# Mixer output projection reordered tile by tile, with the weight-slab rings of the output projection and the early second-FFN pairs rearranged

A Trainium2 kernel in raw Bass, reviewed for correctness before it was run.

## The reference

~~~python
import jax, jax.numpy as jnp
from jax import lax
import numpy as np
D_MODEL = 1024
BATCH = 1
SEQ = 128
DEPTH = 1
DEC_BATCH = 1
DEC_SEQ = 512
PAST_LEN = 128
GRID_W = 64
N_FOUR_GROUPS = 4
FOUR_GROUP = 128
FOUR_W = N_FOUR_GROUPS * FOUR_GROUP
N_HEADS = 4
HEAD_K = 128
HEAD_V = 128
HGRN_K_W = N_HEADS * HEAD_K
HGRN_V_W = N_HEADS * HEAD_V
D_FF = 2816
CHUNK = 32
N_MOD = 9
EPS = 1e-6
IN_COLS = FOUR_W + 3 * HGRN_K_W + 2 * HGRN_V_W + 2 * D_MODEL
kernel_name = "hybrid_fnet_hgrn2_macaron_diffusion_step"
def rms_norm(x, gain):
    xf = x.astype(jnp.float32)
    y = xf * lax.rsqrt(jnp.mean(xf * xf, axis=-1, keepdims=True) + EPS)
    return (y * gain.astype(jnp.float32)).astype(x.dtype)
def swiglu(h, w_in, w_out):
    g, u = jnp.split(h @ w_in, 2, axis=-1)
    return (jax.nn.silu(g) * u) @ w_out
def fourier_mix(u, rows):
    B, L, _ = u.shape
    uf = u.astype(jnp.float32)
    if rows is None:
        uf = uf.reshape(B, L, N_FOUR_GROUPS, FOUR_GROUP)
        y = jnp.fft.fftn(uf, axes=(1, 3), norm="ortho").real
    else:
        uf = uf.reshape(B, rows, GRID_W, N_FOUR_GROUPS, FOUR_GROUP)
        y = jnp.fft.fftn(uf, axes=(1, 2, 4), norm="ortho").real
    return y.reshape(B, L, FOUR_W).astype(u.dtype)
def _to_chunks(a):
    B, L, H, E = a.shape
    return a.reshape(B, L // CHUNK, CHUNK, H, E).transpose(1, 0, 3, 2, 4)
def hgrn2_scan(q, f, v, s0):
    B, L, H, _ = q.shape
    log_f = jnp.log(f)
    k = 1.0 - f
    tril = jnp.tril(jnp.ones((CHUNK, CHUNK), dtype=bool))[:, :, None]
    def step(S, inp):
        qc, lfc, kc, vc = inp
        b = jnp.cumsum(lfc, axis=2)
        diff = b[:, :, :, None, :] - b[:, :, None, :, :]
        decay = jnp.where(tril, jnp.exp(jnp.where(tril, diff, 0.0)), 0.0)
        A = jnp.sum(qc[:, :, :, None, :] * kc[:, :, None, :, :] * decay, axis=-1)
        o = (jnp.einsum('bhts,bhsv->bhtv', A, vc)
             + jnp.einsum('bhtk,bhkv->bhtv', qc * jnp.exp(b), S))
        b_last = b[:, :, -1:, :]
        S = (jnp.exp(b_last[:, :, 0, :])[..., None] * S
             + jnp.einsum('bhsk,bhsv->bhkv', kc * jnp.exp(b_last - b), vc))
        return S, o
    s_final, o = lax.scan(step, s0, (_to_chunks(q), _to_chunks(log_f), _to_chunks(k), _to_chunks(v)))
    o = o.transpose(1, 0, 3, 2, 4).reshape(B, L, H, v.shape[-1])
    return o, s_final
def mixer(h, w_in, w_four, hgrn_gain, w_hgrn, w_out, lb, s0_f, s0_b, rows):
    B, L, _ = h.shape
    splits = [int(s) for s in np.cumsum([FOUR_W, HGRN_K_W, HGRN_K_W, HGRN_K_W, HGRN_V_W, HGRN_V_W, D_MODEL])]
    u, q, zf, zb, i, g, ga, gb = jnp.split(h @ w_in, splits, axis=-1)
    branch_a = fourier_mix(u, rows) @ w_four
    qh = jax.nn.silu(q.astype(jnp.float32)).reshape(B, L, N_HEADS, HEAD_K)
    vh = i.astype(jnp.float32).reshape(B, L, N_HEADS, HEAD_V)
    f_f = (lb[0] + (1.0 - lb[0]) * jax.nn.sigmoid(zf.astype(jnp.float32))).reshape(B, L, N_HEADS, HEAD_K)
    f_b = (lb[1] + (1.0 - lb[1]) * jax.nn.sigmoid(zb.astype(jnp.float32))).reshape(B, L, N_HEADS, HEAD_K)
    o_f, s_f = hgrn2_scan(qh, f_f, vh, s0_f)
    o_b, s_b = hgrn2_scan(jnp.flip(qh, 1), jnp.flip(f_b, 1), jnp.flip(vh, 1), s0_b)
    o = o_f + jnp.flip(o_b, 1)
    o = o * lax.rsqrt(jnp.mean(o * o, axis=-1, keepdims=True) + EPS)
    o = o.reshape(B, L, HGRN_V_W) * hgrn_gain.astype(jnp.float32) * jax.nn.silu(g.astype(jnp.float32))
    branch_b = o.astype(h.dtype) @ w_hgrn
    merged = jax.nn.sigmoid(ga) * branch_a + jax.nn.sigmoid(gb) * branch_b
    return merged @ w_out, s_f, s_b
def trunk_layer(x, cond, w_mod, b_mod, norm_pre, norm_post, ffn_w_in, ffn_w_out,
                w_in, w_four, hgrn_gain, w_hgrn, w_out, lb, s0_f, s0_b, rows):
    mod = (jax.nn.silu(cond) @ w_mod + b_mod)[:, None, :]
    sh1, sc1, g1, sh2, sc2, g2, sh3, sc3, g3 = jnp.split(mod, N_MOD, axis=-1)
    h = rms_norm(x, norm_pre[0]) * (1.0 + sc1) + sh1
    x = x + 0.5 * g1 * rms_norm(swiglu(h, ffn_w_in[0], ffn_w_out[0]), norm_post[0])
    h = rms_norm(x, norm_pre[1]) * (1.0 + sc2) + sh2
    m, s_f, s_b = mixer(h, w_in, w_four, hgrn_gain, w_hgrn, w_out, lb, s0_f, s0_b, rows)
    x = x + g2 * rms_norm(m, norm_post[1])
    h = rms_norm(x, norm_pre[2]) * (1.0 + sc3) + sh3
    x = x + 0.5 * g3 * rms_norm(swiglu(h, ffn_w_in[1], ffn_w_out[1]), norm_post[2])
    return x, s_f, s_b
def setup_inputs(seed: int = 0) -> dict:
    key = jax.random.key(seed)
    ks = jax.random.split(key, 17)
    n = jax.random.normal
    f32 = jnp.float32
    return {
        "x_prompt": n(ks[0], (BATCH, SEQ, D_MODEL), f32),
        "x_sample": n(ks[1], (DEC_BATCH, DEC_SEQ, D_MODEL), f32),
        "state_hgrn": 0.5 * n(ks[2], (DEC_BATCH, DEPTH, 2, N_HEADS, HEAD_K, HEAD_V), f32),
        "c": n(ks[3], (DEC_BATCH, D_MODEL), f32),
        "c_ctx": n(ks[4], (D_MODEL,), f32),
        "w_mod": 0.5 * D_MODEL ** -0.5 * n(ks[5], (DEPTH, D_MODEL, N_MOD * D_MODEL), f32),
        "b_mod": 0.01 * n(ks[6], (DEPTH, N_MOD * D_MODEL), f32),
        "norm_pre": 1.0 + 0.05 * n(ks[7], (DEPTH, 3, D_MODEL), f32),
        "norm_post": 1.0 + 0.05 * n(ks[8], (DEPTH, 3, D_MODEL), f32),
        "ffn_w_in": D_MODEL ** -0.5 * n(ks[9], (DEPTH, 2, D_MODEL, 2 * D_FF), f32),
        "ffn_w_out": D_FF ** -0.5 * n(ks[10], (DEPTH, 2, D_FF, D_MODEL), f32),
        "w_in": D_MODEL ** -0.5 * n(ks[11], (DEPTH, D_MODEL, IN_COLS), f32),
        "w_four": FOUR_W ** -0.5 * n(ks[12], (DEPTH, FOUR_W, D_MODEL), f32),
        "hgrn_gain": 1.0 + 0.05 * n(ks[13], (DEPTH, HGRN_V_W), f32),
        "w_hgrn": HGRN_V_W ** -0.5 * n(ks[14], (DEPTH, HGRN_V_W, D_MODEL), f32),
        "w_out": D_MODEL ** -0.5 * n(ks[15], (DEPTH, D_MODEL, D_MODEL), f32),
        "lb_logits": 0.5 * n(ks[16], (DEPTH + 1, 2, HGRN_K_W), f32),
    }
def reference(x_prompt, x_sample, state_hgrn, c, c_ctx, w_mod, b_mod, norm_pre, norm_post,
              ffn_w_in, ffn_w_out, w_in, w_four, hgrn_gain, w_hgrn, w_out, lb_logits):
    lb_all = jnp.cumsum(jax.nn.softmax(lb_logits.astype(jnp.float32), axis=0), axis=0)
    rows = x_sample.shape[1] // GRID_W
    y_prompt = x_prompt
    zero_state = jnp.zeros((x_prompt.shape[0], N_HEADS, HEAD_K, HEAD_V), jnp.float32)
    layer_states = []
    for l in range(DEPTH):
        y_prompt, s_f, s_b = trunk_layer(
            y_prompt, c_ctx[None, :], w_mod[l], b_mod[l], norm_pre[l], norm_post[l],
            ffn_w_in[l], ffn_w_out[l], w_in[l], w_four[l], hgrn_gain[l], w_hgrn[l], w_out[l],
            lb_all[l], zero_state, zero_state, None)
        layer_states.append(jnp.stack([s_f, s_b], axis=1))
    new_state_hgrn = jnp.stack(layer_states, axis=1).astype(x_prompt.dtype)
    y_sample = x_sample
    for l in range(DEPTH):
        y_sample, _, _ = trunk_layer(
            y_sample, c, w_mod[l], b_mod[l], norm_pre[l], norm_post[l],
            ffn_w_in[l], ffn_w_out[l], w_in[l], w_four[l], hgrn_gain[l], w_hgrn[l], w_out[l],
            lb_all[l], state_hgrn[:, l, 0].astype(jnp.float32), state_hgrn[:, l, 1].astype(jnp.float32), rows)
    return (y_prompt, y_sample, new_state_hgrn)
_drawn_inputs = setup_inputs
def setup_inputs(seed=0):
    import zlib
    import numpy as np
    out = dict(_drawn_inputs(seed))
    spreads = {}
    factors = {'state_hgrn': 8.0, 'norm_post': 3.451, 'hgrn_gain': 6.248}
    for name, (base, spread) in spreads.items():
        noise = np.random.default_rng([zlib.crc32(name.encode()), seed]).standard_normal(out[name].shape)
        drawn = base * np.exp(spread * noise) if base else spread * noise
        out[name] = __import__('jax').numpy.asarray(drawn.astype(out[name].dtype))
    for name, factor in factors.items():
        out[name] = (out[name] * factor).astype(out[name].dtype)
    return out
~~~

## The kernel before

This version passed the check below.

Parts that the change does not touch are left out, as marked.

~~~python
import concourse.bass as bass
from concourse import mybir
P = 128
D = 1024
KT = D // P
CTX, LAT = 128, 512
T = CTX + LAT
HALF = T // 2
QT = T // 4
NCH = T // P
DFF = 2816
FT = DFF // P
NH = 4
NMOD = 9
EPS = 1e-6
TB = T * 4
WIDE = 512
W_IN_Q, W_IN_ZF, W_IN_ZB, W_IN_V, W_IN_G, W_IN_GA, W_IN_GB = 512, 1024, 1536, 2048, 2560, 3072, 4096
fp32 = mybir.dt.float32
fp32r = mybir.dt.float32r
u8 = mybir.dt.uint8
ACT = mybir.ActivationFunctionType
ALU = mybir.AluOpType
GROUP = ((0, 1, 2), (3, 4))
G_COLS = ((0, 384), (384, 640))
EARLY_PAIRS = 4
KEEP = [6, 7, 8, 9, 10]
STAGES = [
    ("in0", 2 * FT, [0, 1, 2], False),
    ("out0A", FT, [2, 0, 1, 3], False), ("out0B", FT, [1, 4, 5, 2, 0], False),
    ("vuA", 8, [2, 0, 1] + KEEP, False), ("vuB", 8, [2, 0, 1] + KEEP, True),
    ("heads", 4 * NH, [2, 0, 1], False),
    ("merge", 3 * KT, [0, 1, 2], False),
    ("woA", KT, [0, 1, 2] + KEEP, False), ("woB", KT, [0, 1, 2] + KEEP, True),
    ("in1A", 2 * EARLY_PAIRS, [0, 1, 2] + KEEP, False), ("in1B", 2 * EARLY_PAIRS, [0, 1, 2] + KEEP, True),
    ("in1", 2 * (FT - EARLY_PAIRS), [0, 1, 2], False),
    ("out1A", FT, [0, 1, 2, 3], False), ("out1B", FT, [2, 4, 5, 0, 1], False),
]
EARLY_GATES = 3
MERGE = [(kind, n) for n in range(EARLY_GATES) for kind in ("ga", "gb")]
MERGE += [("br", n) for n in range(EARLY_GATES)]
MERGE += [(kind, n) for n in range(EARLY_GATES, KT) for kind in ("ga", "gb", "br")]
MOD_EARLY = 4
MOD_LATE = NMOD * D // 512 - MOD_EARLY
MOD_LATE_FREE = MOD_LATE
KEYS = [(0, 0), (0, 1), (0, 2), (0, 3), (1, 0), (1, 2), (1, 3), (1, 4)]
HB = 33
NLAT = 8 * HB
NF = NLAT + CTX
def plan():
    base, buf, free, order, need, fresh = {}, [], [], [], [], []
    held, landed = {}, {}
    for name, count, ring, again in STAGES:
        base[name] = len(buf)
        for n in range(count):
            i = len(buf)
            s = ring[n % len(ring)]
            buf.append(s)
            if again:
                free.append(None)
                order.append(order[i - count])
                need.append(None)
            else:
                free.append(held.get(s, -1))
                order.append(len(fresh))
                fresh.append(i)
                two_loads = name[:2] in ("vu", "wo") or name[:3] == "out" or (name == "merge" and MERGE[n][0] == "br")
                landed[s] = landed.get(s, 0) + (32 if two_loads else 16)
                need.append(landed[s])
            held[s] = i
    base["end"] = len(buf)
    half = FT // 2
    for f in ("0", "1"):
        free[base[f"out{f}A"] + 3] = base[f"out{f}A"] - 1
        free[base[f"out{f}B"] + 1] = base[f"out{f}A"] + half + 5
        free[base[f"out{f}B"] + 2] = base[f"out{f}A"] + half + 9
    for n, k in enumerate((11, 14, 17, 21, 21)):
        free[base["vuA"] + 3 + n] = base["out0B"] + half + k // 2
    branch = base["merge"] + MERGE.index(("br", 3))
    for n, after in enumerate((branch, branch, branch, base["woA"] - 1, base["woA"] - 1)):
        free[base["woA"] + 3 + n] = after
    for n, after in enumerate((base["woA"] - 1, base["woA"] - 1) + (base["in1A"] - 1,) * 3):
        free[base["in1A"] + 3 + n] = after
    return base, buf, free, order, need, fresh
def hybrid_step_kernel(nc, x_prompt, x_sample, state_hgrn, c, c_ctx, w_mod, b_mod, norm_pre, norm_post,
                       ffn_w_in, ffn_w_out, w_in, w_four, hgrn_gain, w_hgrn, w_out, lb_logits,
                       t_const, t_dft, t_mask, y_prompt, y_sample, new_state):
    BASE, BUF, FREE, ORDER, NEED, FRESH = plan()
    top = [(nc.sbuf_base + 31) // 32 * 32]
    def place(name, shape, dtype, at=None):
        size = mybir.dt.size(dtype)
        for n in shape[1:]:
            size *= n
        if at is None:
            at = top[0]
            top[0] = (at + size + 31) // 32 * 32
        return nc.alloc_sbuf_tensor_at(name, shape, dtype, offset=at)
    XTOK = place("XTOK", [P, NCH, D], fp32)
# ... lines 99 to 101 left out
    YB = place("YB", [P, KT, T], fp32, at=h_at)
# ... lines 103 to 108 left out
    TT = [place(f"TT{s}", [P, T], fp32) for s in (0, 1)]
# ... lines 110 to 113 left out
    SEL = place("SEL", [P, 4, P], fp32)
    RQ = place("RQ", [P, QT], fp32)
    VA = place("VA", [P, 120], fp32)
    VB = place("VB", [P, 36], fp32)
    MV = place("MV", [P, NMOD * KT, 2], fp32)
    Avec = place("Avec", [P, 3, KT, 2], fp32)
    Gvec = place("Gvec", [P, 3, KT, 2], fp32)
    LB = place("LB", [P, 5, 8], fp32)
    mask = place("mask", [P, 7, P], u8)
    ST = place("ST", [P, 8, NCH], fp32)
# ... lines 124 to 132 left out
    FIXED = [slab_buffer(f"W{s}", slab_at[s]) for s in range(3)]
    FIXED.append(slab_buffer("W3", h_at + KT * TB, T))
    FIXED += [slab_buffer(f"W{s}", tile_at(n), T) for s, n in ((4, FT + 4), (5, FT + 12))]
    KEPT = {
# ... lines 137 to 143 left out
    W = []
    for name, count, _, _ in STAGES:
        W += [FIXED[s] if s < 6 else KEPT[name][s - 6] for s in BUF[len(W):len(W) + count]]
    JUNK = place("JUNK", [P, WIDE], fp32, at=tt2_at)
    GROW = place("GROW", [48, P], fp32, at=tt2_at)
    DFTS = place("DFTS", [P, 512], fp32, at=tt2_at)
    XH = place("XH", [P, KT, T], fp32, at=tile_at(0))
# ... lines 151 to 158 left out
    VT = place("VT", [P, NCH, WIDE], fp32, at=tile_at(0))
    UT = place("UT", [P, NCH, WIDE], fp32, at=tile_at(4))
    QD = place("QD", [P, 2, 2, T], fp32, at=tile_at(8))
    KD = place("KD", [P, 2, 2, T], fp32, at=tile_at(12))
    FD = place("FD", [P, 2, 2, T], fp32, at=tile_at(16))
    GT = place("GT", [P, NH, T], fp32, at=tile_at(20))
    AT = place("AT", [P, T], fp32, at=tile_at(24))
    KX = [place(f"KX{n}", [P, T], fp32, at=tile_at(25 + n)) for n in range(2)]
    OSQ = place("OSQ", [P, T], fp32, at=tile_at(27))
    KTOK = place("KTOK", [P, 8, P], fp32, at=tile_at(28))
    SV = place("SV", [P, 2, 4, P], fp32, at=tile_at(28) + 4096)
    SO = place("SO", [P, 2, P], fp32, at=tile_at(28) + 8192)
    vri_at = tile_at(28) + 9216
    VRI = place("VRI", [P, 2, NF], fp32, at=vri_at)
    YF = place("YF", [P, NH, T], fp32, at=vri_at + 2 * TB)
    dft_at = vri_at + 6 * TB
    DFTL = place("DFTL", [P, 8, 512], fp32, at=dft_at)
    SGA = [place(f"SGA{n}", [P, T], fp32, at=tile_at(4 + n)) for n in range(EARLY_GATES)]
    SGB = [place(f"SGB{n}", [P, T], fp32, at=at) for n, at in enumerate((tile_at(7), vri_at, vri_at + TB))]
# ... lines 178 to 181 left out
    Olo = [place(f"Olo{g}", [P, T], fp32r, at=tile_at(n)) for g, n in enumerate((28, 29, 30, 17))]
    MGhi = place("MGhi", [P, KT, T], fp32r, at=tile_at(0))
    MGlo = place("MGlo", [P, KT, T], fp32r, at=tile_at(8))
    g_rows = nc.dram_tensor("g_rows", [48, P], fp32, kind="Internal").ap()
    PP = [nc.alloc_psum_tensor(f"PP{n}", [P, 2, 512], fp32) for n in range(4)]
# ... lines 187 to 194 left out
    def two(ap):
        return ap.rearrange("p (a b) -> p a b", a=2)
    def tile_cols(t):
        return slice(t * P, (t + 1) * P)
    sems = {}
    def sem(name):
        if name not in sems:
            sems[name] = nc.alloc_semaphore(name)
        return sems[name]
    raw_full = [sem(f"raw_full{s}") for s in range(11)]
    hi_done, lo_done = sem("hi_done"), sem("lo_done")
    slab_done = sem("slab_done")
    AFTER_SLAB = ((4, 10, 16), (2, 3, 4))
    OUT_A, OUT_B = ("out0A", "woA", "out1A"), ("out0B", "woB", "out1B")
    def out_stage(b, grp):
        return (OUT_A, OUT_B)[grp][b]
    def out_slabs(b):
        return KT // 2 if b == 1 else FT // 2
    def y_bank(b, t, blk):
        if b == 1:
            return ((t, 3 + t) if t < 3 else (t + 3, t - 3))[blk]
        return ((4 + t, (7, 0, 1)[t]) if t < 3 else (t - 1, t + 1))[blk]
    def y_seq(b, t, blk):
        return b * 10 + (3 * blk + t if t < 3 else 6 + 2 * blk + t - 3)
    def y_need(b, t, blk):
        grp = int(t > 2)
        if t in (2, 4):
            return slab_done, BASE[out_stage(b, grp)] + (blk + 1) * out_slabs(b)
        return sem("y_done"), b * 6 + ((2 * blk + t) if t < 3 else 4 + blk) + 1
    def t_banks(b):
        return (2, 3) if b == 1 else (6, 7)
    def cond(t):
        return int(t > 0)
    def gains_of(t):
        return HL32[:, :, 3 * P:4 * P] if t == 0 else HL32[:, :, 4 * P:5 * P]
    def level_ap(tensor, hd, first, tokens, h):
        base = tensor[:, 0, hd % 2, first:first + tokens]
        return bass.AP(base.tensor, base.offset,
                       [[4 * T, P], [2 * h, tokens // (2 * h)], [2 * T + h, 2], [1, h]])
    def pair_of(hd, lev):
# ... lines 235 to 238 left out
    def _(sp):
# ... lines 240 to 253 left out
        def load(i, k0, kn, src):
            if FREE[i] >= 0:
                sp.wait_ge(slab_done, FREE[i] + 1)
            sp.dma_start(W[i][2][:, k0:k0 + kn, :], src).then_inc(raw_full[BUF[i]], 16)
        def load_wide(i, w, k, first_col):
            if FREE[i] >= 0:
                sp.wait_ge(slab_done, FREE[i] + 1)
            s = BUF[i]
            for kk in range(2):
# ... lines 263 to 272 left out
        def load_gains(b):
            sp.wait_ge(sem("g_out"), 16)
            sp.wait_ge(slab_done, BASE[OUT_A[b]])
            for cnd in range(2):
                src = bass.AP(g_rows.tensor, g_rows.offset + (16 * b + cnd) * P, [[0, P], [2 * P, KT], [1, P]])
# ... lines 278 to 342 left out
    def _(pool):
        for n, i in enumerate(FRESH):
# ... lines 345 to 347 left out
            for k in range(0, KT, step):
                m = nc.gpsimd.tensor_tensor(lo[:, k:k + step, :], full[:, k:k + step, :],
                                            hi[:, k:k + step, :].bitcast(fp32), ALU.subtract)
            m.then_inc(lo_done, 1)
    @block.tensor
    def _(pe):
        mm = nc.tensor.matmul
        def passes(i, hi, lo):
            return enumerate(((W[i][0], hi), (W[i][0], lo), (W[i][1], hi)))
        def slab_ready(i):
            pe.wait_ge(lo_done, ORDER[i] + 1)
        def slab(i, outs, x, spans, k_of=range(KT), lead=True, tail=True):
            for n, k in enumerate(k_of):
                hi, lo = x[n]
                for a, (w, src) in passes(i, hi, lo):
                    for out, (c0, c1) in zip(outs, spans):
                        m = mm(out[:, 0:c1 - c0], w[:, k, :], src[:, c0:c1],
                               start=lead and n == 0 and a == 0, stop=tail and n == len(x) - 1 and a == 2)
            return m
        SPAN2 = ((0, HALF), (HALF, T))
        def both(n):
            return PP[n][:, 0, :], PP[n][:, 1, :]
        h_tiles = [(Hhi[:, k, :], Hlo[:, k, :]) for k in range(KT)]
        def wide(i, hi, lo, k, tiles, bank_of, lead, tail, done=None):
            slab_ready(i)
            for t in tiles:
                out = quads(bank(bank_of(t)))
                for kk in range(2):
                    wh, wl = (w[:, 4 * kk:4 * kk + 4, :] for w in W[i][0:2])
                    xh, xl = hi[:, k + kk, tile_cols(t)], lo[:, k + kk, tile_cols(t)]
                    mm(out, xh, wh, start=lead and kk == 0, stop=False)
                    mm(out, xh, wl, start=False, stop=False)
                    m = mm(out, xl, wh, start=False, stop=tail and kk == 1)
                if tail and done and t != tiles[-1]:
                    m.then_inc(sem(done), 1)
            m.then_inc(slab_done, 1)
        def stat(src, pr, one):
            for q in range(4):
                m = mm(PP[pr][32 * q:32 * q + 32, 0, 0:QT], one[:, 0:32], src[:, q * QT:(q + 1) * QT],
                       start=True, stop=True)
            return m
        def spread(pr):
            for q in range(4):
                at = q % 2 * QT
                m = mm(PP[pr][:, q // 2, at:at + QT], SEL[:, q, :], RQ[:, :], start=True, stop=True)
            return m
        def transpose(out, in_):
            k = in_.shape[0]
# ... lines 396 to 400 left out
        pe.wait_ge(sem("ones_set"), 2)
        def mod_slab(w, i, first=False):
            for k in range(KT):
                q = k % 4
                m = mm(PP[3][32 * q:32 * q + 32, 0, :], S2[:, k, 30 - 2 * i:62 - 2 * i], w[:, k, :],
                       start=first and k < 4, stop=k >= 4, skip_group_check=not first)
            m.then_inc(sem("mod_mm"), 1)
        def early_mod(i):
# ... lines 409 to 437 left out
        fold_mod(0, modrow)
        def to_features(b, t):
            n = b * NCH + t
            pe.wait_ge(sem("x_hat"), n + 1)
            if t == 0:
                for done in ("y_ss", "y_g"):
                    pe.wait_ge(sem(done), y_seq(b, 0, 1) + 1)
            else:
                pe.wait_ge(sem("h_32"), n)
                pe.wait_ge(sem("h_32b"), n)
            for k in range(KT):
                m = transpose(bank(t_banks(b)[k // 4])[:, k % 4 * P:(k % 4 + 1) * P], YB[:, k, tile_cols(t)])
            m.then_inc(sem("x_T"), 1)
        def out_group(b, grp, hi, lo, ready):
            i = BASE[out_stage(b, grp)]
            n = out_slabs(b)
            for m in range(2 * n):
                blk, k = m // n, 2 * (m % n)
                if grp == 0 and blk == 0:
                    pe.wait_ge(sem(ready[0]), ready[1] + k + 2)
                if m % n == 0:
                    out_banks_free(b, grp, blk)
                wide(i + m, hi, lo, k, GROUP[grp], lambda t: y_bank(b, t, blk), m % n == 0, m % n == n - 1, "y_done")
                if grp == 1 and b < 2 and m in AFTER_SLAB[b]:
                    to_features(b, AFTER_SLAB[b].index(m))
        def out_banks_free(b, grp, blk):
            if b != 1:
                if grp == 0 and blk == 1:
                    pe.wait_ge(sem("gate_ready"), FT if b == 0 else 2 * FT + EARLY_PAIRS)
                elif grp == 1 and blk == 0:
                    pe.wait_ge(sem("hid_ready"), FT if b == 0 else 2 * FT + EARLY_PAIRS)
                elif grp == 1:
                    for done in ("y_ss", "y_g"):
                        pe.wait_ge(sem(done), y_seq(b, 1, 0) + 1)
                else:
                    pe.wait_ge(sem("g_rows"), 1)
            elif grp == 0 and blk == 0:
                pe.wait_ge(sem("ga_ready"), KT)
                pe.wait_ge(sem("gb_ready"), KT)
            elif grp == 0:
                pe.wait_ge(sem("branch_a"), KT)
            elif blk == 0:
                pe.wait_ge(sem("branch_b"), KT)
            else:
                for done in ("y_ss", "y_g"):
                    pe.wait_ge(sem(done), y_seq(b, 1, 0) + 1)
        def ffn_pair(i, n, g_outs, u_outs, spans):
            slab_ready(i)
            if n:
                pe.wait_ge(sem("gate_ready"), n)
            slab(i, g_outs, h_tiles, spans).then_inc(slab_done, 1)
            slab_ready(i + 1)
            if n:
                pe.wait_ge(sem("hid_ready"), n)
            slab(i + 1, u_outs, h_tiles, spans).then_inc(slab_done, 1)
        slab_ready(1)
        order = [(s, k) for k in range(KT // 2) for s in range(2)]
        order += [(s, k) for s in range(2) for k in range(KT // 2, KT)]
        for s, k in order:
# ... lines 497 to 503 left out
            if k == KT - 1:
                m.then_inc(slab_done, 1)
        for j in range(FT):
            if j:
# ... lines 508 to 521 left out
        for grp, stage in enumerate(("vuA", "vuB")):
            for m in range(8):
# ... lines 524 to 526 left out
                if m % 4 == 0:
                    if grp == 0:
                        for done in ("y_ss", "y_g"):
                            pe.wait_ge(sem(done), y_seq(0, 4, blk) + 1)
                    else:
                        pe.wait_ge(sem("vu_out"), 2 if blk == 0 else 4)
# ... lines 533 to 537 left out
        def quarter(i, pr, part):
# ... lines 539 to 542 left out
            if part == 3:
                m.then_inc(slab_done, 1)
        def diagonal(hd):
            pe.wait_ge(sem("ks_ready"), hd + 1)
# ... lines 547 to 658 left out
        def gate(m, n, pr):
# ... lines 660 to 664 left out
            else:
                pe.wait_ge(sem("gb_ready" if pr else "ga_ready"), n)
        def branch(m, n):
            i = merge + m
            if n == 0:
# ... lines 670 to 674 left out
            slab(i, both(2), [(Yhi[k], Ylo[k]) for k in range(NH)], SPAN2, range(NH))
            slab(i, both(3), [(Ohi[k], Olo[k]) for k in range(NH)], SPAN2, range(NH, KT)).then_inc(slab_done, 1)
        for m, (kind, n) in enumerate(MERGE):
            if kind == "br":
                branch(m, n)
                continue
            pr = int(kind == "gb")
            gate(m, n, pr)
            for part in range(4):
                quarter(merge + m, pr, part)
                if m < 3 and part % 2:
                    level(last, 2 * m + 2 + part // 2)
                if m == 3 and part == 0:
                    keys_to_tokens(last)
                if m == 3 and part == 1:
                    key_values(last)
                if m == 3 and part == 3:
                    outputs(last)
                if m == 4 and part == 0:
                    output_stat(last)
                if m == 4 and part == 2:
                    output_spread(last)
        out_group(1, 0, MGhi, MGlo, ("mg_done", 0))
        out_group(1, 1, MGhi, MGlo, None)
        pe.wait_ge(sem("h_lo"), NCH + 3)
        for j in range(EARLY_PAIRS):
            if j == 0:
                for done in ("y_ss", "y_g"):
                    pe.wait_ge(sem(done), y_seq(1, 2, 1) + 1)
            for u in range(2):
                i = BASE["in1A"] + 2 * j + u
                slab_ready(i)
                if j:
                    pe.wait_ge(sem("hid_ready" if u else "gate_ready"), FT + j)
                slab(i, (bank(4 + u),), h_tiles, (G_COLS[0],)).then_inc(slab_done, 1)
                if j == 1:
                    to_features(1, 3 + u)
        pe.wait_ge(sem("h_lo"), 2 * NCH)
        for j in range(EARLY_PAIRS):
            for u in range(2):
                i = BASE["in1B"] + 2 * j + u
                slab_ready(i)
                pe.wait_ge(sem("hid_ready" if u else "gate_ready"), FT + EARLY_PAIRS + j)
                slab(i, (bank(6 + u),), h_tiles, (G_COLS[1],)).then_inc(slab_done, 1)
        for j in range(EARLY_PAIRS, FT):
            ffn_pair(BASE["in1"] + 2 * (j - EARLY_PAIRS), FT + EARLY_PAIRS + j, both(0), both(1), SPAN2)
        out_group(2, 0, Mhi, Mlo, ("mid_lo", FT + EARLY_PAIRS))
        out_group(2, 1, Mhi, Mlo, None)
    @block.scalar
    def _(act):
        A = nc.scalar.activation
        prepared = [0]
        def next_hi():
# ... lines 728 to 730 left out
            A(W[i][0], W[i][2], ACT.Copy).then_inc(hi_done, 1)
        def after_slab(i, lag=1):
            act.wait_ge(slab_done, i + 1)
            for _ in range(2):
                if prepared[0] < len(FRESH) and FREE[FRESH[prepared[0]]] <= i - lag:
                    next_hi()
        act.wait_ge(sem("vec_T"), 2)
# ... lines 738 to 766 left out
        for k in range(KT):
            act.wait_ge(sem("h0_32"), k + 1)
            A(Hhi[:, k, :], HL32[:, k, :], ACT.Copy).then_inc(sem("h0_hi"), 1)
        def y_square(b, t, blk):
            done, count = y_need(b, t, blk)
            act.wait_ge(done, count)
            if y_seq(b, t, blk):
                act.wait_ge(sem("y_ss"), y_seq(b, t, blk))
            A(JUNK[:, :], bank(y_bank(b, t, blk)), ACT.Square, accum_out=ST[:, blk, t:t + 1]).then_inc(sem("y_ss"), 1)
        def y_std(b, t):
            act.wait_ge(sem("y_sum"), b * NCH + t + 1)
            A(ST[:, 3, t:t + 1], ST[:, 2, t:t + 1], ACT.Sqrt, bias=EPS, scale=1.0 / D).then_inc(sem("y_sd"), 1)
        def x_square(b, t):
            n = b * NCH + t
            act.wait_ge(sem("x_new"), n + 1)
# ... lines 782 to 784 left out
            A(ST[:, 6, t:t + 1], ST[:, 5, t:t + 1], ACT.Sqrt, bias=EPS, scale=1.0 / D).then_inc(sem("x_sd"), 1)
        def x_hat(b, t):
            act.wait_ge(sem("x_r"), b * NCH + t + 1)
            A(YB[:, :, tile_cols(t)], quads(XTOK[:, t, :]), ACT.Copy, scale=ST[:, 7, t:t + 1])\
                .then_inc(sem("x_hat"), 1)
        def h_hi(b, t):
            act.wait_ge(sem("h_32"), b * NCH + t + 1)
            act.wait_ge(sem("h_32b"), b * NCH + t + 1)
            A(Hhi[:, :, tile_cols(t)], HL32[:, :, tile_cols(t)], ACT.Copy).then_inc(sem("h_hi"), 1)
        def h_high_half(b, t):
            act.wait_ge(sem("x_T"), b * NCH + t + 1)
            cnd = cond(t)
# ... lines 797 to 799 left out
            m.then_inc(sem("h_32b"), 1)
        def out_group(b, grp):
            i = BASE[out_stage(b, grp)]
            n = out_slabs(b)
            for m in range(2 * n):
                after_slab(i + m, 2 if grp else 1)
                if m == n - 1:
                    for t in GROUP[grp]:
                        y_square(b, t, 0)
                if grp == 1 and b < 2:
                    first_steps(b, m)
                if grp == 1 and b == 2 and m in (0, 1, 2):
                    y_std(b, m)
            for t in GROUP[grp]:
                y_square(b, t, 1)
        def first_steps(b, m):
            if b == 0:
                t, step = m // 6, m % 6
                if t < 3 and step == 0:
                    y_std(b, t)
                elif t < 3 and step == 1:
                    x_square(b, t)
                elif t < 3 and step == 2:
                    x_hat(b, t)
                elif t < 3 and step == 5:
                    h_high_half(b, t)
                    h_hi(b, t)
            elif m == 0:
                x_square(b, 2)
                x_hat(b, 2)
            elif m in (2, 3, 4):
                h_high_half(b, m - 2)
                h_hi(b, m - 2)
        def first_steps_at_once(b):
            for t in GROUP[0]:
                y_std(b, t)
            x_square(b, 0)
            x_hat(b, 0)
            x_square(b, 1)
            x_hat(b, 1)
        def second_steps(b, m):
            if m in (0, 1):
                if m == 0:
                    y_std(b, 3)
                    y_std(b, 4)
                x_square(b, 3 + m)
                x_hat(b, 3 + m)
            elif m in (3, 4):
                h_high_half(b, m)
                h_hi(b, m)
        def gate_out(n, outs):
            if n:
                act.wait_ge(sem("hid_ready"), n)
            A(outs[0], outs[1], ACT.Silu).then_inc(sem("gate_ready"), 1)
        def hidden_hi(n, j, c0, c1):
            act.wait_ge(sem("hid_ready"), n + 1)
            A(Mhi[:, j, c0:c1], TT[1][:, c0:c1], ACT.Copy).then_inc(sem("mid_hi"), 1)
        for j in range(FT):
            after_slab(2 * j)
            gate_out(j, (two(TT[0][:, :]), halves(0)))
            after_slab(2 * j + 1)
            hidden_hi(j, j, 0, T)
            if j == MOD_LATE - 1:
# ... lines 863 to 882 left out
        def evac_slab(h, m):
            i = heads + 4 * h + m
            act.wait_ge(slab_done, i + 1)
            if m == 1:
                if h:
# ... lines 888 to 960 left out
        def gate_sigmoid(m, n, pr):
            act.wait_ge(slab_done, merge + m + 1)
            if n < EARLY_GATES:
                dst = (SGB if pr else SGA)[n]
# ... lines 965 to 977 left out
        def merged_hi(n):
            act.wait_ge(sem("mg_ready"), n + 1)
            A(MGhi[:, n, :], TT[2][:, :], ACT.Copy).then_inc(sem("mg_hi"), 1)
        for m, (n, pr) in enumerate(((0, 0), (0, 1), (1, 0))):
            level_keys(last, 2 * m + 2)
            level_keys(last, 2 * m + 3)
# ... lines 984 to 992 left out
            o_high(hd)
        gate_sigmoid(4, 2, 0)
        o_high(last)
        gate_sigmoid(5, 2, 1)
        for m, (kind, n) in enumerate(MERGE):
            if m < 2 * EARLY_GATES:
                continue
            if kind == "br":
                after_slab(merge + m)
                merged_hi(n)
            else:
                gate_sigmoid(m, n, int(kind == "gb"))
        out_group(1, 0)
        first_steps_at_once(1)
        out_group(1, 1)
        for stage, grp in (("in1A", 0), ("in1B", 1)):
            c0, c1 = G_COLS[grp]
            for j in range(EARLY_PAIRS):
                n = FT + grp * EARLY_PAIRS + j
                after_slab(BASE[stage] + 2 * j)
                gate_out(n, (TT[0][:, c0:c1], bank(4 + 2 * grp)[:, 0:c1 - c0]))
                if grp == 0:
                    second_steps(1, 2 * j)
                after_slab(BASE[stage] + 2 * j + 1)
                hidden_hi(n, j, c0, c1)
                if grp == 0:
                    second_steps(1, 2 * j + 1)
        for j in range(EARLY_PAIRS, FT):
            i = BASE["in1"] + 2 * (j - EARLY_PAIRS)
            after_slab(i)
            gate_out(FT + EARLY_PAIRS + j, (two(TT[0][:, :]), halves(0)))
            after_slab(i + 1)
            hidden_hi(FT + EARLY_PAIRS + j, j, 0, T)
        out_group(2, 0)
        out_group(2, 1)
        y_std(2, 3)
        y_std(2, 4)
    @block.vector
    def _(dve):
        V = nc.vector
# ... lines 1033 to 1085 left out
        for k in range(KT):
# ... lines 1087 to 1089 left out
            V.tensor_tensor(Hlo[:, k, :], HL32[:, k, :], Hhi[:, k, :].bitcast(fp32), ALU.subtract)\
                .then_inc(sem("h0_ready"), 1)
        def y_gain(b, t, blk):
            dve.wait_ge(sem("g_in"), 32 * (b + 1))
            dve.wait_ge(sem("y_ss"), y_seq(b, t, blk) + 1)
            V.tensor_tensor(YB[:, 4 * blk:4 * blk + 4, tile_cols(t)], quads(bank(y_bank(b, t, blk))),
                            gains_of(t)[:, 4 * blk:4 * blk + 4, :], ALU.mult).then_inc(sem("y_g"), 1)
        def y_sum(b, t):
            dve.wait_ge(sem("y_ss"), y_seq(b, t, 1) + 1)
            V.tensor_tensor(ST[:, 2, t:t + 1], ST[:, 0, t:t + 1], ST[:, 1, t:t + 1], ALU.add)\
                .then_inc(sem("y_sum"), 1)
        def x_add(b, t):
            dve.wait_ge(sem("y_sd"), b * NCH + t + 1)
            link(V.reciprocal(ST[:, 4, t:t + 1], ST[:, 3, t:t + 1]))
            dve.wait_ge(sem("y_g"), y_seq(b, t, 1) + 1)
            V.scalar_tensor_tensor(quads(XTOK[:, t, :]), YB[:, :, tile_cols(t)], ST[:, 4, t:t + 1],
                                   quads(XTOK[:, t, :]), ALU.mult, ALU.add).then_inc(sem("x_new"), 1)
        def x_scale(b, t):
            dve.wait_ge(sem("x_sd"), b * NCH + t + 1)
            V.reciprocal(ST[:, 7, t:t + 1], ST[:, 6, t:t + 1]).then_inc(sem("x_r"), 1)
        def h_affine(b, t):
            dve.wait_ge(sem("x_T"), b * NCH + t + 1)
            cnd = cond(t)
            for k in range(KT // 2):
                m = V.tensor_scalar(HL32[:, k, tile_cols(t)], bank(t_banks(b)[0])[:, k * P:(k + 1) * P],
                                    Avec[:, b + 1, k, cnd:cnd + 1], MV[:, 3 * (b + 1) * KT + k, cnd:cnd + 1],
                                    ALU.mult, ALU.add)
            m.then_inc(sem("h_32"), 1)
        def h_low(b, t):
            dve.wait_ge(sem("h_hi"), b * NCH + t + 1)
            V.tensor_tensor(Hlo[:, :, tile_cols(t)], HL32[:, :, tile_cols(t)], Hhi[:, :, tile_cols(t)].bitcast(fp32),
                            ALU.subtract).then_inc(sem("h_lo"), 1)
        def first_group(b):
            for blk in range(2):
                for t in GROUP[0]:
                    y_gain(b, t, blk)
            if b == 1:
                for t in GROUP[0]:
                    y_sum(b, t)
                for t in GROUP[0]:
                    x_add(b, t)
                    x_scale(b, t)
                for t in GROUP[0]:
                    h_affine(b, t)
                    h_low(b, t)
            else:
                for t in GROUP[0]:
                    y_sum(b, t)
                    x_add(b, t)
                    if b == 0:
                        x_scale(b, t)
                        h_affine(b, t)
                        h_low(b, t)
            for blk in range(2):
                for t in GROUP[1]:
                    y_gain(b, t, blk)
            y_sum(b, 3)
            y_sum(b, 4)
            x_add(b, 3)
            x_add(b, 4)
        def hidden(n, j, c0, c1, u):
            dve.wait_ge(sem("gate_ready"), n + 1)
            if n:
                dve.wait_ge(sem("mid_hi"), n)
                dve.wait_ge(sem("mid_lo"), n)
            if c1 - c0 == T:
                V.tensor_tensor(two(TT[1][:, :]), two(TT[0][:, :]), u, ALU.mult).then_inc(sem("hid_ready"), 1)
            else:
                V.tensor_tensor(TT[1][:, c0:c1], TT[0][:, c0:c1], u, ALU.mult).then_inc(sem("hid_ready"), 1)
            dve.wait_ge(sem("mid_hi"), n + 1)
            V.tensor_tensor(Mlo[:, j, c0:c1], TT[1][:, c0:c1], Mhi[:, j, c0:c1].bitcast(fp32), ALU.subtract)\
                .then_inc(sem("mid_lo"), 1)
        for j in range(FT):
            dve.wait_ge(slab_done, 2 * j + 2)
            hidden(j, j, 0, T, halves(1))
            if j == MOD_LATE:
# ... lines 1166 to 1329 left out
        o_low(last)
        for m, (kind, n) in enumerate(MERGE):
            if kind != "br":
                continue
            a, b = (SGA[n], SGB[n]) if n < EARLY_GATES else (TT[0], TT[1])
            dve.wait_ge(slab_done, BASE["merge"] + m + 1)
            dve.wait_ge(sem("gb_ready"), n + 1)
            V.tensor_tensor(two(a[:, :]), two(a[:, :]), halves(2), ALU.mult).then_inc(sem("branch_a"), 1)
            V.tensor_tensor(two(b[:, :]), two(b[:, :]), halves(3), ALU.mult).then_inc(sem("branch_b"), 1)
            dve.wait_ge(sem("branch_a"), n + 1)
            dve.wait_ge(sem("branch_b"), n + 1)
            if n:
                dve.wait_ge(sem("mg_done"), n)
            V.tensor_tensor(TT[2][:, :], a[:, :], b[:, :], ALU.add).then_inc(sem("mg_ready"), 1)
            dve.wait_ge(sem("mg_hi"), n + 1)
            V.tensor_tensor(MGlo[:, n, :], TT[2][:, :], MGhi[:, n, :].bitcast(fp32), ALU.subtract)\
                .then_inc(sem("mg_done"), 1)
        first_group(1)
        c0, c1 = G_COLS[0]
        def early_hidden(grp, j):
            c0, c1 = G_COLS[grp]
            dve.wait_ge(slab_done, BASE[("in1A", "in1B")[grp]] + 2 * j + 2)
            hidden(FT + grp * EARLY_PAIRS + j, j, c0, c1, bank(5 + 2 * grp)[:, 0:c1 - c0])
        x_scale(1, 3)
        early_hidden(0, 0)
        x_scale(1, 4)
        early_hidden(0, 1)
        h_affine(1, 3)
        h_low(1, 3)
        h_affine(1, 4)
        h_low(1, 4)
        early_hidden(0, 2)
        early_hidden(0, 3)
        for j in range(EARLY_PAIRS):
            early_hidden(1, j)
        for j in range(EARLY_PAIRS, FT):
            dve.wait_ge(slab_done, BASE["in1"] + 2 * (j - EARLY_PAIRS) + 2)
            hidden(FT + EARLY_PAIRS + j, j, 0, T, halves(1))
        first_group(2)
    block_cm.__exit__(None, None, None)
_INS = ["x_prompt", "x_sample", "state_hgrn", "c", "c_ctx", "w_mod", "b_mod", "norm_pre", "norm_post", "ffn_w_in",
        "ffn_w_out", "w_in", "w_four", "hgrn_gain", "w_hgrn", "w_out", "lb_logits"]
_OUTS = [(1, 128, 1024), (1, 512, 1024), (1, 1, 2, 4, 128, 128)]
def _tables():
# ... lines 1374 to 1380 left out
    row, col = t // 64, t % 64
    turn_lat = 2 * np.pi * ((8 * (row[:, None] * row[None, :] % 8) + col[:, None] * col[None, :] % 64) % 64) / 64
    lat = [f(turn_lat).reshape(4, P, LAT).transpose(1, 0, 2).reshape(P, 4 * LAT) / 256 for f in (np.cos, np.sin)]
    dft = np.concatenate([np.cos(turn), -np.sin(turn), np.cos(turn) / P, np.sin(turn) / P] + lat, axis=1)
    x = n[:, None] ^ n[None, :]
    mask = np.stack([(x >> k) == 1 for k in range(7)], axis=1)
    return {"t_const": const, "t_dft": dft.astype(np.float32), "t_mask": mask.astype(np.float32)}
def kernel(**inputs):
# ... lines 1389 to 1395 left out
    for name, a in feed:
        arrays[f"in_{name}"] = a
        args.append(nc.dram_tensor(f"in_{name}", a.shape, _mybir.dt.from_np(a.dtype), kind="ExternalInput").ap())
    for i, shape in enumerate(_OUTS):
        args.append(nc.dram_tensor(f"out_{i}", shape, _mybir.dt.float32, kind="ExternalOutput").ap())
# ... lines 1401 to 1404 left out
~~~

## The change

The boundary between the mixer and the second FFN is reorganised so that each token tile finishes its output projection early. Its norm, residual, transpose and affine steps then overlap with the matmuls of the next tiles. PE gets `mixer_out`, ScalarE gets `mixer_boundary`, and VectorE gets one loop over the five tiles. The slab rings of `woA` and `in1A` now start with the kept buffers, whose memory is free sooner, so that the first weights of each stage are loaded ahead of need.

~~~diff
--- before.py
+++ after.py
@@ -30,10 +30,12 @@
     ("out0A", FT, [2, 0, 1, 3], False), ("out0B", FT, [1, 4, 5, 2, 0], False),
     ("vuA", 8, [2, 0, 1] + KEEP, False), ("vuB", 8, [2, 0, 1] + KEEP, True),
     ("heads", 4 * NH, [2, 0, 1], False),
     ("merge", 3 * KT, [0, 1, 2], False),
-    ("woA", KT, [0, 1, 2] + KEEP, False), ("woB", KT, [0, 1, 2] + KEEP, True),
-    ("in1A", 2 * EARLY_PAIRS, [0, 1, 2] + KEEP, False), ("in1B", 2 * EARLY_PAIRS, [0, 1, 2] + KEEP, True),
+    ("woA", KT, KEEP[:3] + [0, 1, 2] + KEEP[3:], False),
+    ("woB", KT, KEEP[:3] + [0, 1, 2] + KEEP[3:], True),
+    ("in1A", 2 * EARLY_PAIRS, KEEP[:2] + [0, 1, 2] + KEEP[2:], False),
+    ("in1B", 2 * EARLY_PAIRS, KEEP[:2] + [0, 1, 2] + KEEP[2:], True),
     ("in1", 2 * (FT - EARLY_PAIRS), [0, 1, 2], False),
     ("out1A", FT, [0, 1, 2, 3], False), ("out1B", FT, [2, 4, 5, 0, 1], False),
 ]
 EARLY_GATES = 3
@@ -76,12 +78,12 @@
         free[base[f"out{f}B"] + 2] = base[f"out{f}A"] + half + 9
     for n, k in enumerate((11, 14, 17, 21, 21)):
         free[base["vuA"] + 3 + n] = base["out0B"] + half + k // 2
     branch = base["merge"] + MERGE.index(("br", 3))
-    for n, after in enumerate((branch, branch, branch, base["woA"] - 1, base["woA"] - 1)):
-        free[base["woA"] + 3 + n] = after
-    for n, after in enumerate((base["woA"] - 1, base["woA"] - 1) + (base["in1A"] - 1,) * 3):
-        free[base["in1A"] + 3 + n] = after
+    for n, after in ((0, branch), (1, branch), (2, branch), (6, base["woA"] - 1), (7, base["woA"] - 1)):
+        free[base["woA"] + n] = after
+    for n, after in ((0, "woA"), (1, "woA"), (5, "in1A"), (6, "in1A"), (7, "in1A")):
+        free[base["in1A"] + n] = base[after] - 1
     return base, buf, free, order, need, fresh
 def hybrid_step_kernel(nc, x_prompt, x_sample, state_hgrn, c, c_ctx, w_mod, b_mod, norm_pre, norm_post,
                        ffn_w_in, ffn_w_out, w_in, w_four, hgrn_gain, w_hgrn, w_out, lb_logits,
                        t_const, t_dft, t_mask, y_prompt, y_sample, new_state):
@@ -203,9 +205,9 @@
         return sems[name]
     raw_full = [sem(f"raw_full{s}") for s in range(11)]
     hi_done, lo_done = sem("hi_done"), sem("lo_done")
     slab_done = sem("slab_done")
-    AFTER_SLAB = ((4, 10, 16), (2, 3, 4))
+    AFTER_SLAB = (4, 10, 16)
     OUT_A, OUT_B = ("out0A", "woA", "out1A"), ("out0B", "woB", "out1B")
     def out_stage(b, grp):
         return (OUT_A, OUT_B)[grp][b]
     def out_slabs(b):
@@ -214,9 +216,11 @@
         if b == 1:
             return ((t, 3 + t) if t < 3 else (t + 3, t - 3))[blk]
         return ((4 + t, (7, 0, 1)[t]) if t < 3 else (t - 1, t + 1))[blk]
     def y_seq(b, t, blk):
-        return b * 10 + (3 * blk + t if t < 3 else 6 + 2 * blk + t - 3)
+        if t < 3:
+            return b * 10 + 3 * blk + t
+        return b * 10 + (6 + 2 * (t - 3) + blk if b == 1 else 6 + 2 * blk + t - 3)
     def y_need(b, t, blk):
         grp = int(t > 2)
         if t in (2, 4):
             return slab_done, BASE[out_stage(b, grp)] + (blk + 1) * out_slabs(b)
@@ -367,9 +371,9 @@
         SPAN2 = ((0, HALF), (HALF, T))
         def both(n):
             return PP[n][:, 0, :], PP[n][:, 1, :]
         h_tiles = [(Hhi[:, k, :], Hlo[:, k, :]) for k in range(KT)]
-        def wide(i, hi, lo, k, tiles, bank_of, lead, tail, done=None):
+        def wide(i, hi, lo, k, tiles, bank_of, lead, tail, done=None, used_up=True):
             slab_ready(i)
             for t in tiles:
                 out = quads(bank(bank_of(t)))
                 for kk in range(2):
@@ -377,11 +381,12 @@
                     xh, xl = hi[:, k + kk, tile_cols(t)], lo[:, k + kk, tile_cols(t)]
                     mm(out, xh, wh, start=lead and kk == 0, stop=False)
                     mm(out, xh, wl, start=False, stop=False)
                     m = mm(out, xl, wh, start=False, stop=tail and kk == 1)
-                if tail and done and t != tiles[-1]:
+                if tail and done and (t != tiles[-1] or not used_up):
                     m.then_inc(sem(done), 1)
-            m.then_inc(slab_done, 1)
+            if used_up:
+                m.then_inc(slab_done, 1)
         def stat(src, pr, one):
             for q in range(4):
                 m = mm(PP[pr][32 * q:32 * q + 32, 0, 0:QT], one[:, 0:32], src[:, q * QT:(q + 1) * QT],
                        start=True, stop=True)
@@ -457,10 +462,35 @@
                     pe.wait_ge(sem(ready[0]), ready[1] + k + 2)
                 if m % n == 0:
                     out_banks_free(b, grp, blk)
                 wide(i + m, hi, lo, k, GROUP[grp], lambda t: y_bank(b, t, blk), m % n == 0, m % n == n - 1, "y_done")
-                if grp == 1 and b < 2 and m in AFTER_SLAB[b]:
-                    to_features(b, AFTER_SLAB[b].index(m))
+                if grp == 1 and b == 0 and m in AFTER_SLAB:
+                    to_features(b, AFTER_SLAB.index(m))
+        def mixer_out():
+            i, n = BASE["woA"], KT // 2
+            pe.wait_ge(sem("mg_done"), 2)
+            out_banks_free(1, 0, 0)
+            for m in range(n):
+                if m:
+                    pe.wait_ge(sem("mg_done"), 2 * m + 2)
+                wide(i + m, MGhi, MGlo, 2 * m, GROUP[0], lambda t: y_bank(1, t, 0), m == 0, m == n - 1, "y_done")
+            out_banks_free(1, 0, 1)
+            for t in GROUP[0]:
+                for m in range(n):
+                    wide(i + n + m, MGhi, MGlo, 2 * m, (t,), lambda t: y_bank(1, t, 1), m == 0, m == n - 1,
+                         "y_done" if t < 2 else None, t == 2)
+                    if t == 2 and m == 1:
+                        to_features(1, 0)
+            i = BASE["woB"]
+            out_banks_free(1, 1, 0)
+            out_banks_free(1, 1, 1)
+            for t in GROUP[1]:
+                for m in range(2 * n):
+                    blk = m // n
+                    wide(i + m, MGhi, MGlo, 2 * (m % n), (t,), lambda t: y_bank(1, t, blk), m % n == 0,
+                         m % n == n - 1, "y_done" if t == 3 else None, t == 4)
+                    if (t, m) in ((3, 2), (3, 5), (4, 5)):
+                        to_features(1, {(3, 2): 1, (3, 5): 2, (4, 5): 3}[t, m])
         def out_banks_free(b, grp, blk):
             if b != 1:
                 if grp == 0 and blk == 1:
                     pe.wait_ge(sem("gate_ready"), FT if b == 0 else 2 * FT + EARLY_PAIRS)
@@ -693,10 +723,9 @@
                 if m == 4 and part == 0:
                     output_stat(last)
                 if m == 4 and part == 2:
                     output_spread(last)
-        out_group(1, 0, MGhi, MGlo, ("mg_done", 0))
-        out_group(1, 1, MGhi, MGlo, None)
+        mixer_out()
         pe.wait_ge(sem("h_lo"), NCH + 3)
         for j in range(EARLY_PAIRS):
             if j == 0:
                 for done in ("y_ss", "y_g"):
@@ -706,10 +735,10 @@
                 slab_ready(i)
                 if j:
                     pe.wait_ge(sem("hid_ready" if u else "gate_ready"), FT + j)
                 slab(i, (bank(4 + u),), h_tiles, (G_COLS[0],)).then_inc(slab_done, 1)
-                if j == 1:
-                    to_features(1, 3 + u)
+                if (j, u) == (0, 1):
+                    to_features(1, 4)
         pe.wait_ge(sem("h_lo"), 2 * NCH)
         for j in range(EARLY_PAIRS):
             for u in range(2):
                 i = BASE["in1B"] + 2 * j + u
@@ -823,21 +852,44 @@
                     x_hat(b, t)
                 elif t < 3 and step == 5:
                     h_high_half(b, t)
                     h_hi(b, t)
-            elif m == 0:
-                x_square(b, 2)
-                x_hat(b, 2)
-            elif m in (2, 3, 4):
-                h_high_half(b, m - 2)
-                h_hi(b, m - 2)
-        def first_steps_at_once(b):
+        def mixer_boundary():
+            i = BASE["woA"]
+            for m in range(KT // 2):
+                after_slab(i + m)
             for t in GROUP[0]:
-                y_std(b, t)
-            x_square(b, 0)
-            x_hat(b, 0)
-            x_square(b, 1)
-            x_hat(b, 1)
+                y_square(1, t, 0)
+            for t in GROUP[0]:
+                y_square(1, t, 1)
+                y_std(1, t)
+                x_square(1, t)
+                x_hat(1, t)
+                if t:
+                    h_high_half(1, t - 1)
+                    h_hi(1, t - 1)
+            for m in range(KT // 2, KT):
+                after_slab(i + m)
+            y_square(1, 3, 0)
+            h_high_half(1, 2)
+            h_hi(1, 2)
+            y_square(1, 3, 1)
+            y_std(1, 3)
+            x_square(1, 3)
+            x_hat(1, 3)
+            i = BASE["woB"]
+            for m in range(KT // 2):
+                after_slab(i + m, 4)
+            y_square(1, 4, 0)
+            after_slab(i + 4, 4)
+            h_high_half(1, 3)
+            h_hi(1, 3)
+            for m in range(5, KT):
+                after_slab(i + m, 4)
+            y_square(1, 4, 1)
+            y_std(1, 4)
+            x_square(1, 4)
+            x_hat(1, 4)
         def second_steps(b, m):
             if m in (0, 1):
                 if m == 0:
                     y_std(b, 3)
@@ -1001,23 +1053,20 @@
                 after_slab(merge + m)
                 merged_hi(n)
             else:
                 gate_sigmoid(m, n, int(kind == "gb"))
-        out_group(1, 0)
-        first_steps_at_once(1)
-        out_group(1, 1)
+        mixer_boundary()
         for stage, grp in (("in1A", 0), ("in1B", 1)):
             c0, c1 = G_COLS[grp]
             for j in range(EARLY_PAIRS):
                 n = FT + grp * EARLY_PAIRS + j
                 after_slab(BASE[stage] + 2 * j)
                 gate_out(n, (TT[0][:, c0:c1], bank(4 + 2 * grp)[:, 0:c1 - c0]))
-                if grp == 0:
-                    second_steps(1, 2 * j)
                 after_slab(BASE[stage] + 2 * j + 1)
                 hidden_hi(n, j, c0, c1)
-                if grp == 0:
-                    second_steps(1, 2 * j + 1)
+                if (grp, j) == (0, 0):
+                    h_high_half(1, 4)
+                    h_hi(1, 4)
         for j in range(EARLY_PAIRS, FT):
             i = BASE["in1"] + 2 * (j - EARLY_PAIRS)
             after_slab(i)
             gate_out(FT + EARLY_PAIRS + j, (two(TT[0][:, :]), halves(0)))
@@ -1122,25 +1171,15 @@
         def first_group(b):
             for blk in range(2):
                 for t in GROUP[0]:
                     y_gain(b, t, blk)
-            if b == 1:
-                for t in GROUP[0]:
-                    y_sum(b, t)
-                for t in GROUP[0]:
-                    x_add(b, t)
+            for t in GROUP[0]:
+                y_sum(b, t)
+                x_add(b, t)
+                if b == 0:
                     x_scale(b, t)
-                for t in GROUP[0]:
                     h_affine(b, t)
                     h_low(b, t)
-            else:
-                for t in GROUP[0]:
-                    y_sum(b, t)
-                    x_add(b, t)
-                    if b == 0:
-                        x_scale(b, t)
-                        h_affine(b, t)
-                        h_low(b, t)
             for blk in range(2):
                 for t in GROUP[1]:
                     y_gain(b, t, blk)
             y_sum(b, 3)
@@ -1343,22 +1382,30 @@
             V.tensor_tensor(TT[2][:, :], a[:, :], b[:, :], ALU.add).then_inc(sem("mg_ready"), 1)
             dve.wait_ge(sem("mg_hi"), n + 1)
             V.tensor_tensor(MGlo[:, n, :], TT[2][:, :], MGhi[:, n, :].bitcast(fp32), ALU.subtract)\
                 .then_inc(sem("mg_done"), 1)
-        first_group(1)
-        c0, c1 = G_COLS[0]
+        for t in GROUP[0]:
+            y_gain(1, t, 0)
+        for t in range(NCH):
+            if t > 2:
+                y_gain(1, t, 0)
+                h_affine(1, t - 1)
+                h_low(1, t - 1)
+            y_gain(1, t, 1)
+            y_sum(1, t)
+            x_add(1, t)
+            x_scale(1, t)
+            if t in (1, 2):
+                h_affine(1, t - 1)
+                h_low(1, t - 1)
         def early_hidden(grp, j):
             c0, c1 = G_COLS[grp]
             dve.wait_ge(slab_done, BASE[("in1A", "in1B")[grp]] + 2 * j + 2)
             hidden(FT + grp * EARLY_PAIRS + j, j, c0, c1, bank(5 + 2 * grp)[:, 0:c1 - c0])
-        x_scale(1, 3)
         early_hidden(0, 0)
-        x_scale(1, 4)
-        early_hidden(0, 1)
-        h_affine(1, 3)
-        h_low(1, 3)
         h_affine(1, 4)
         h_low(1, 4)
+        early_hidden(0, 1)
         early_hidden(0, 2)
         early_hidden(0, 3)
         for j in range(EARLY_PAIRS):
             early_hidden(1, j)
~~~

## The check

The check is the build for the chip, then a run in the instruction-level simulator with its race detector on. The run must end, and the outputs must be finite and agree with the reference within bounds. The ways it can end:

A. it passes
B. a data race: two accesses to the same memory (SBUF, PSUM or DRAM) that nothing orders, a PSUM bank conflict among them
C. a semaphore race: a wait that different increments can meet, or an increment or clear that is not ordered with a wait and can change what the wait sees
D. deadlock or hang: instructions wait on each other for ever, whether the build finds the cycle, the simulator stops, or the run times out
E. NaN or inf turns up in an output or on the way
F. wrong values: finite, but they differ from the reference by more than the check allows
G. a read of memory that was never written or still holds another tile's data, or an access out of bounds
H. the build refuses the kernel: no space, an operand or instruction that the hardware rules do not allow, or a check of the builder such as low-precision accumulation
I. the chip stops the program with an error

## The review, before the run

**Numbering.** Stage bases are merge 120, woA 144, woB 152, in1A 160, in1B 168 and in1 176. `("br", 3)` is slab 131.

**PSUM banks: safe.**
- `y_bank(1, ...)` gives banks 0–2, then 3–5, then 6 and 0 for tile 3, and 7 and 1 for tile 4.
- Banks 0–2 wait for `ga_ready` and `gb_ready` 8. Banks 3–5 add `branch_a` 8, and banks 6 and 7 wait for `branch_b` 8.
- Reuse of banks 0 and 1 waits for `y_ss` and `y_g` at 12.
- Transposes use banks 2 and 3. Tile 0 waits for 14, which covers sequences 12 and 13; later tiles wait for `h_32` and `h_32b`.
- `y_gain` waits for `y_ss`, so ScalarE and VectorE do not read one bank together.

**Counts: safe.**
- The new `y_seq` gives 10–15 for the first group, then 16, 17 for tile 3 and 18, 19 for tile 4. This is the order in which both engines issue.
- `y_done` rises 7, 8 (block 0), 9, 10 (block 1), 11, 12 (tile 3), matching `y_need`.
- `used_up` is true only for tile 2 or 4 in the split loops, so `slab_done` still counts each slab once, in order.

**Progress: no cycle found.**
- ScalarE prepares 143, 144 after slab 141; 145, 146 after 142; 147, 148 after 143; 149, 150 after 144; 151, 160 after 145; 161 after 146. This assumes the cut part of `gate_sigmoid` prepares as `after_slab` does.
- Slab 162 follows slab 159, and 163, 164 follow slab 160.
- Each `to_features` finds its `x_hat` and the previous tile's evacuation already issued.

**SBUF reuse: mostly closed.**
- `h_affine(1, 3)` overwrites the context gains after tile 0 has used them. `h_affine(1, 4)` comes after `y_gain(1, 4, 1)`.
- JUNK shares TT[2], and PE's `mg_done` 8 wait orders it.
- `KEPT` is not shown. The first three kept-buffer loads of woA, now slabs 144–146, go three merge slabs earlier, so their FREE value of 131 carries more weight than before.

**Least trusted: `raw_full[6]` and `raw_full[7]`.** There is one semaphore per slab buffer number, and `load` waits only for `slab_done` at `FREE[i] + 1`.

For an ordinary ring slot, FREE is the previous user. Its consumption proves that ScalarE already passed the earlier `raw_full` wait. The in1A override breaks that: `(0, "woA"), (1, "woA")` gives slabs 160 and 161 FREE 143, the last merge slab. Their predecessors on the same semaphores are slabs 144 and 145.

In the old ring, slabs 160–162 used buffers 0–2 and waited for slabs 152–154. SP's program order therefore put the kept loads after the whole of woA. Now 160 and 161 are the first in1A loads, and SP issues them once `slab_done` reaches 144, before PE needs slab 144 at all.

Counts on `raw_full[6]`: vuA 32, slab 144 two DMAs to 64, slab 160 one DMA to 80. ScalarE's wait for 64 can be met by one DMA of slab 144 plus the DMA of slab 160. `raw_full[7]` has the same fault with 145 and 161.

No path orders the wait first. PE's slab 143 needs `lo_done` and hence `hi_done` for slab 143. ScalarE waits for slab 144 only after issuing that conversion, and for slab 145 later still. The branch waits reach only back to n = 6. SP's queue order does not help either, because the Trainium skill's DMA page says completions from one issuing engine are not FIFO and asks for one semaphore per in-flight slot.

In likely timing slab 144 lands well before slab 160 starts, so the numbers would probably be right. A detector that follows ordering should still object to the semaphore.

**Numerics and shapes.** Each output's accumulation order is unchanged, and `start`/`stop` fall on m 0 and 3 of each block.

Chances: A 0.29, B 0.11, C 0.50, D 0.04, E 0.01, F 0.02, G 0.02, H 0.01, I 0.00.

Forecast: C

## The result

The version failed with a semaphore race.

~~~text
SemaphoreRace: SP (I-610) increments semaphore 106:raw_full6 from 64 to 80 and is not ordered after Activation (I-11812)'s wait for it >= 64, which can be met by SP (I-582) (incremented it to 48), SP (I-583) (incremented it to 64) and also by SP (I-583) (incremented it to 64) and this update: on hardware the wait may pass after either.
~~~

## The repair

A later version passed the same check. Against the failing version:

~~~diff
--- before.py
+++ after.py
@@ -75,20 +75,20 @@
     for f in ("0", "1"):
         free[base[f"out{f}A"] + 3] = base[f"out{f}A"] - 1
         free[base[f"out{f}B"] + 1] = base[f"out{f}A"] + half + 5
         free[base[f"out{f}B"] + 2] = base[f"out{f}A"] + half + 9
     for n, k in enumerate((11, 14, 17, 21, 21)):
         free[base["vuA"] + 3 + n] = base["out0B"] + half + k // 2
     branch = base["merge"] + MERGE.index(("br", 3))
     for n, after in ((0, branch), (1, branch), (2, branch), (6, base["woA"] - 1), (7, base["woA"] - 1)):
         free[base["woA"] + n] = after
-    for n, after in ((0, "woA"), (1, "woA"), (5, "in1A"), (6, "in1A"), (7, "in1A")):
-        free[base["in1A"] + n] = base[after] - 1
+    for n, after in ((0, base["woA"]), (1, base["woA"] + 1)) + tuple((n, base["in1A"] - 1) for n in (5, 6, 7)):
+        free[base["in1A"] + n] = after
     return base, buf, free, order, need, fresh
 def hybrid_step_kernel(nc, x_prompt, x_sample, state_hgrn, c, c_ctx, w_mod, b_mod, norm_pre, norm_post,
                        ffn_w_in, ffn_w_out, w_in, w_four, hgrn_gain, w_hgrn, w_out, lb_logits,
                        t_const, t_dft, t_mask, y_prompt, y_sample, new_state):
     BASE, BUF, FREE, ORDER, NEED, FRESH = plan()
     top = [(nc.sbuf_base + 31) // 32 * 32]
     def place(name, shape, dtype, at=None):
         size = mybir.dt.size(dtype)
         for n in shape[1:]:
~~~

## Why

**The lines.** `raw_full = [sem(f"raw_full{s}") for s in range(11)]` gives one semaphore per buffer number. `load` guards a DMA only with `sp.wait_ge(slab_done, FREE[i] + 1)`. The change placed some of the kept buffers first in the rings and wrote `for n, after in ((0, "woA"), (1, "woA"), (5, "in1A"), (6, "in1A"), (7, "in1A")):` with `free[base["in1A"] + n] = base[after] - 1`.

**The arithmetic.** The stage counts put woA at slab 144, woB at 152 and in1A at 160. Buffer 6 is loaded for one vuA slab (two loads, 32), for slab 144 (two loads, to 64) and for slab 160 (one load, to 80). These are the values in the message: 48 and 64 from I-582 and I-583, then 64 to 80 from I-610, against ScalarE's wait for 64. I-610 is therefore the load of slab 160, and the wait is the one for slab 144.

**The order of events.**
- Slab 160 has FREE 143, so SP issues its load once `slab_done` is 144, when the last merge slab is finished.
- That slab needed the conversions up to slab 143. ScalarE's wait for slab 144 comes after that conversion.
- Nothing therefore puts the wait for 64 before the increment to 80. One DMA of slab 144 and the DMA of slab 160 could together bring the count to 64.

**Why the earlier version passed.** It also gave FREE 143 to two kept slabs, but at ring positions 3 and 4. Ahead of them in the load order stood slabs 160–162 on buffers 0–2, whose FREE values were 152–154. If SP loads in slab order (its loop is not shown), it issued the kept loads only after every woA slab had been used. Moving the kept buffers to positions 0 and 1 removed that hidden guard and left the value 143 in place.

**The repair.** `((0, base["woA"]), (1, base["woA"] + 1))` sets FREE to 144 and 145, the slabs that last used semaphores 6 and 7 for a load. SP now waits until PE has finished slab 144. PE starts that slab behind `pe.wait_ge(lo_done, ORDER[i] + 1)`. `lo_done` follows Pool's subtraction, which reads the high part that ScalarE writes after its `raw_full` wait. The wait has then passed before the next increment is issued. This is a true ordering, so it cures the race and does not merely quiet the check.

The entries for positions 5, 6 and 7 keep the value `base["in1A"] - 1`, only written in another form. `mixer_out`, `mixer_boundary`, `y_seq`, the VectorE loop and the woA overrides are untouched by the repair, and the repaired version passes with them.

**Memory.** Kept buffers are chosen by `KEPT[name][s - 6]`, so one number may stand for different bytes in different stages. Slab 144's weights are used again in woB, yet the repaired version may load slab 160 as soon as slab 144 is done, before woB, and passes with the race detector on. The bytes were therefore free by then; no run shows whether they were already free at slab 143.

**Not settled.** The message names only `raw_full6`. By the same count slab 161 meets slab 145 on `raw_full7`, and the repair moves both; changing only one was not run. No run shows whether wrong values ever appeared.

## On a chip

Harm is possible: the Trainium skill's DMA page says that when two DMAs in flight share one semaphore, the later one's early completions can fill the count, and it reports stale data read this way on trn2. Here ScalarE could convert part of slab 144 before it has landed, but only if that load is still in flight when the last merge slab ends. Nothing shown measures whether that happens in practice.

## The review in hindsight

The forecast was right, and the review named the semaphore and the counts 64 and 80 that the message gives. The message names no slabs; the review's slab numbers and its starting count of 32 fit it. The deciding step was to ask what FREE proves besides free memory. "For an ordinary ring slot, FREE is the previous user. Its consumption proves that ScalarE already passed the earlier `raw_full` wait." It then compared the override's 143 with the predecessors 144 and 145.

Comparing with the old ring was as useful, since it showed why the same value had been harmless at positions 3 and 4.

Two statements went further than the code shown. "No path orders the wait first" was argued although some PE waits are cut; the tool confirmed it for `raw_full6` only. "In likely timing slab 144 lands well before slab 160 starts" had no measurement behind it. If SP issues loads in slab order, slab 144 is issued only after the wait for slab 143's buffer (`slab_done` 141), and slab 160 may go at 144. That is a gap of three merge slabs.

## What to carry to other kernels

When several loads share one completion semaphore, the guard on the loads of a new slab must show that the consumer has passed its wait for the previous slab on that semaphore, or that the previous slab's loads have all landed; free memory alone is not enough. After reordering a ring or overriding a "free after" index, list for each semaphore the successive loads, their target counts and the event that releases each one. A value that was safe at one place in a queue may have been protected by the entries ahead of it, so check it again when it moves.
